# A change to a kernel

A Trainium2 kernel in raw Bass. Each change is traced through the code before it is run; then its result is given, and at the end why.

## The inputs

From the reference program:

~~~python
D_MODEL = 1024
BATCH = 1
SEQ = 2048
DEPTH = 1
DEC_BATCH = 1
DEC_SEQ = 64
PAST_LEN = 128
CHUNK = 64
MIX_WIDTH = D_MODEL
ATTN_WIDTH = MIX_WIDTH // 2
POOL_WIDTH = MIX_WIDTH - ATTN_WIDTH
HEAD_DIM = 64
N_HEADS = ATTN_WIDTH // HEAD_DIM
POOL_WINDOWS = (2, 4, 8, 16)
N_POOL_GROUPS = len(POOL_WINDOWS)
POOL_GROUP = POOL_WIDTH // N_POOL_GROUPS
POOL_HIST = max(POOL_WINDOWS) - 1
Q_BLOCK = 128
EPS = 1e-6
IN_COLS = 4 * ATTN_WIDTH + N_HEADS + 2 * POOL_WIDTH
kernel_name = "fox_pool_hybrid_stream_step"
_drawn_inputs = setup_inputs
def setup_inputs(seed: int = 0) -> dict:
    key = jax.random.key(seed)
    ks = jax.random.split(key, 20)
    f32 = jnp.float32
    D = D_MODEL
    nrm = lambda k, s: jax.random.normal(k, s, f32)
    return {
        "x_prompt": nrm(ks[0], (BATCH, SEQ, D)),
        "x_sample": nrm(ks[1], (DEC_BATCH, DEC_SEQ, D)),
        "c_prompt": nrm(ks[2], (BATCH, D)),
        "c_sample": nrm(ks[3], (DEC_BATCH, D)),
        "cache_k": nrm(ks[4], (DEPTH, DEC_BATCH, PAST_LEN, N_HEADS, HEAD_DIM)),
        "cache_v": nrm(ks[5], (DEPTH, DEC_BATCH, PAST_LEN, N_HEADS, HEAD_DIM)),
        "cache_logf": jax.nn.log_sigmoid(nrm(ks[6], (DEPTH, DEC_BATCH, PAST_LEN, N_HEADS)) + 2.0),
        "state_pool": nrm(ks[7], (DEPTH, DEC_BATCH, POOL_HIST, POOL_WIDTH)),
        "norm_g": 1.0 + 0.05 * nrm(ks[8], (DEPTH, D)),
        "w_ada": 0.3 * D ** -0.5 * nrm(ks[9], (DEPTH, D, 3 * D)),
        "b_ada": 0.02 * nrm(ks[10], (DEPTH, 3 * D)),
        "w_in": D ** -0.5 * nrm(ks[11], (DEPTH, D, IN_COLS)),
        "b_f": 0.1 * nrm(ks[12], (DEPTH, N_HEADS)),
        "w_pool": POOL_GROUP ** -0.5 * nrm(ks[13], (DEPTH, N_POOL_GROUPS, POOL_GROUP, POOL_GROUP)),
        "pool_scale": 1.0 + 0.1 * nrm(ks[14], (DEPTH, POOL_WIDTH)),
        "w_out": MIX_WIDTH ** -0.5 * nrm(ks[15], (DEPTH, MIX_WIDTH, D)),
        "final_g": 1.0 + 0.05 * nrm(ks[16], (D,)),
    }
def setup_inputs(seed=0):
    import zlib
    import numpy as np
    out = dict(_drawn_inputs(seed))
    spreads = {}
    factors = {'cache_k': 8.0, 'cache_v': 8.0, 'cache_logf': 8.0, 'state_pool': 8.0, 'pool_scale': 7.873}
    for name, (base, spread) in spreads.items():
        noise = np.random.default_rng([zlib.crc32(name.encode()), seed]).standard_normal(out[name].shape)
        drawn = base * np.exp(spread * noise) if base else spread * noise
        out[name] = __import__('jax').numpy.asarray(drawn.astype(out[name].dtype))
    for name, factor in factors.items():
        out[name] = (out[name] * factor).astype(out[name].dtype)
    return out
~~~

## The kernel

This version passes the check below. Parts that the changes do not touch are left out, as marked.

~~~python
from contextlib import ExitStack
import concourse.bass as bass
from concourse import mybir
F32 = mybir.dt.float32
F32R = mybir.dt.float32r
BF16 = mybir.dt.bfloat16
ALU = mybir.AluOpType
ACT = mybir.ActivationFunctionType
AX = mybir.AxisListType.X
P = 128
D = 1024
KT = D // P
# ... lines 13 to 15 left out
HEADS = 8
# ... lines 17 to 22 left out
T = SEQ + DEC
TC = T + PAST
NQ = SEQ // P
# ... lines 26 to 34 left out
class Scope(ExitStack):
# ... lines 36 to 38 left out
    def sb(self, name, shape, dt=F32):
        return self.enter_context(self.nc.sbuf_tensor(f"{self.tag}_{name}", shape, dt))
    def ps(self, name, shape, dt=F32):
        return self.enter_context(self.nc.psum_tensor(f"{self.tag}_{name}", shape, dt))
    def sem(self, name):
        return self.enter_context(self.nc.semaphore(f"{self.tag}_{name}"))
# ... lines 45 to 48 left out
        self.n, self.kind, self.g = n, kind, g
# ... lines 50 to 56 left out
class Use:
    def __init__(self, j, slots):
        self.j, self.slot, self.turn = j, j % slots, j // slots
# ... lines 60 to 102 left out
M_USES = uses(lambda kind, x: kind in ("cache", "state", "f_sum", "f_turn", "k_rows", "mix", "tails"), M_RING)
# ... lines 104 to 128 left out
def stage_project(nc, io, keep, dram):
# ... lines 130 to 132 left out
    HALF = A // 2
    V_HALF = ((0, HALF + HEADS), (HALF + HEADS, VC))
    GATE_AT = 3
    with Scope(nc, "prj") as s:
# ... lines 137 to 141 left out
        st = s.sb("st", [P, 6, NT])
# ... lines 143 to 151 left out
        one = s.sb("one", [P, P])
# ... lines 153 to 193 left out
        names = ("rows_in", "const", "turned", "cols_ok", "silu_ok", "m_full", "m_row", "m_col", "ab", "g_in", "gb_in",
                 "g_full", "g_ok", "g_out", "small_in", "w_hi", "w_lo", "sq", "var", "rs", "nr", "xn_ok", "xturn", "hf_ok",
                 "hi_ok", "lo_ok", "v_full", "vf_ok", "vhi_ok", "vlo_ok", "cv_in")
        (rows_in, const, turned, cols_ok, silu_ok, m_full, m_row, m_col, ab, g_in, gb_in,
         g_full, g_ok, g_out, small_in, w_hi, w_lo, sq, var, rs, nr, xn_ok, xturn, hf_ok,
         hi_ok, lo_ok, v_full, vf_ok, vhi_ok, vlo_ok, cv_in) = (s.sem(n) for n in names)
# ... lines 200 to 213 left out
        cols, ident = keep["cols"], keep["ident"]
# ... lines 215 to 221 left out
        pair = sc[:, :].rearrange("p (w k) -> p k w", w=2)
# ... lines 223 to 257 left out
        def k_dst(ch, b, n, count):
            off, _ = k_blocks(ch)[b]
# ... lines 260 to 304 left out
        def _(sp):
# ... lines 306 to 393 left out
        def _(pool):
# ... lines 395 to 410 left out
            for t in range(NT):
                n = rows_of(t)
                pool.wait_ge(hi_ok, t + 1)
                pool.tensor_tensor(hlo[:, :, t * P:t * P + n], hf[:, t % 2, :].rearrange("p (k c) -> p k c", k=KT)[:, :, 0:n],
                                   raw(hhi[:, :, t * P:t * P + n]), ALU.subtract).then_inc(lo_ok, 1)
# ... lines 416 to 420 left out
        def _(pe):
            def turn(t):
# ... lines 423 to 433 left out
            def gate():
                pe.wait_ge(g_in, 64)
                pe.wait_ge(hf_ok, KT * (GATE_AT + 1))
                for n in range(2):
                    for k in range(KT):
                        mm = pe.matmul(xps[GATE_SLOT][0:2, n * 512:(n + 1) * 512], pair[:, k, :], graw[:, k, n * 512:(n + 1) * 512],
                                       start=(k == 0), stop=(k == KT - 1))
                mm.then_inc(g_full, 1)
            def value(t):
                n = rows_of(t)
                pe.wait_ge(lo_ok, t + 1)
# ... lines 445 to 459 left out
            for k in range(KT):
                pe.wait_ge(ada_in[k], 16)
                for n in range(4):
                    mm = pe.matmul(ada[n][0:2, :], pair[:, k, :], slab[:, k, n * 512:(n + 1) * 512],
                                   start=(k == 0), stop=(k == KT - 1))
            mm.then_inc(m_full, 1)
            turn(0)
# ... lines 467 to 470 left out
            turn(1)
            for t in range(NT):
                if t == GATE_AT:
                    gate()
                if t + 2 < NT:
                    turn(t + 2)
                value(t)
# ... lines 478 to 544 left out
        def _(act):
# ... lines 546 to 563 left out
            def norm(t):
# ... lines 565 to 568 left out
                act.activation(xn[0:n, t % 2, :], xt[0:n, t % 2, :], ACT.Copy, scale=st[0:n, 5, t:t + 1]).then_inc(xn_ok, 1)
                load_x(t + 2)
            def high(t):
# ... lines 572 to 575 left out
                act.activation(hhi[:, :, t * P:t * P + n], hf[:, t % 2, :].rearrange("p (k c) -> p k c", k=KT)[:, :, 0:n],
                               ACT.Copy).then_inc(hi_ok, 1)
            def values(t):
                n, b = rows_of(t), v_slot(t)
                if t >= 0:
# ... lines 581 to 584 left out
                    act.activation(v_full_of(t)[0:n], src, ACT.Copy).then_inc(vf_ok, 1)
# ... lines 586 to 590 left out
                for d, x in zip(split_slots(t, True), heads(src)):
                    last = act.activation(d[0:n], x, ACT.Copy)
                last.then_inc(vhi_ok, 1)
            def weights(n):
# ... lines 595 to 597 left out
                act.activation(whi[n % 2][:, :, :], wraw[:, :, :], ACT.Copy).then_inc(wt_hi, 1)
# ... lines 599 to 601 left out
            act.activation(sc[:, :], cols[:, ROW_CP:ROW_CP + 2 * KT], ACT.Silu).then_inc(silu_ok, 1)
# ... lines 603 to 608 left out
            for k in range(KT):
                if k % 4 == 0:
                    act.wait_ge(vw_in[k // 4], 48)
                act.activation(vhi_w[:, k, :], vraw[:, k, :], ACT.Copy).then_inc(w_hi, 1)
            act.wait_ge(m_full, 1)
            for n in range(2):
                act.activation(mrow[:, n * 512:(n + 1) * 512], ada[n][0:2, :], ACT.Copy).then_inc(m_row, 1)
# ... lines 616 to 618 left out
            high(0)
            values(-1)
            for t in range(NT):
                if t + 3 < NT:
                    norm(t + 3)
                if t + 1 < NT:
                    high(t + 1)
# ... lines 626 to 634 left out
            for kind, x in PROJECT_EVENTS:
                if kind == "weights":
                    weights(x)
                elif kind == "chunk":
# ... lines 639 to 649 left out
                    if t.kind == "K":
                        act.activation(of[use.slot][:, 0:x.n], src, ACT.Copy).then_inc(kf_ok, 1)
# ... lines 652 to 659 left out
                    elif t.kind == "U":
                        if x.c == 0 and t.g >= 1:
                            act.wait_ge(d_ok, NP * t.g)
                        for to, a0, n in u_pieces(x.c0, x.n):
                            last = act.activation(u[:, to:to + n], src[:, a0:a0 + n], ACT.Copy)
                        last.then_inc(free_a, 1)
                    if t.split:
                        use = HL_USES[x.i]
                        if use.turn:
                            act.wait_ge(hl_out[use.slot], 32 * use.turn)
                        act.activation(ohi[use.slot][:, 0:x.n], src, ACT.Copy, scale=SCALE if t.kind == "Q" else 1.0).then_inc(split_hi, 1)
                elif kind == "cache":
                    use = HL_USES["cache"]
                    m_wait(act, m_done, ("cache", 0), 1)
                    if use.turn:
                        act.wait_ge(hl_out[use.slot], 32 * use.turn)
                    act.activation(ohi[use.slot][:, :], mps[M_USES["cache", 0].slot][:, :], ACT.Copy).then_inc(z_hi, 1)
                elif kind == "f_turn":
# ... lines 678 to 680 left out
                    act.activation(fhi[:, 0, :], bank[:, 0:P], ACT.Copy).then_inc(f_hi, 1)
                    act.activation(fhi[0:2 * HEADS, 1, :], bank[0:2 * HEADS, P:2 * P], ACT.Copy).then_inc(f_hi, 1)
                elif kind == "z":
                    use, w = HL_USES[x], PARTS[x[1]][1]
                    m_wait(act, m_free, ("mix", x), 1)
                    act.wait_ge(hl_out[use.slot], 32 * use.turn)
                    act.activation(ohi[use.slot][:, 0:w], row[ROW_USES["z", x].slot][:, 0:w], ACT.Copy).then_inc(z_hi, 1)
        @block.vector
        def _(dve):
            def stats(t):
# ... lines 691 to 693 left out
                dve.tensor_scalar(r[1], r[0], 1.0 / D, EPS, ALU.mult, ALU.add).then_inc(var, 1)
# ... lines 695 to 699 left out
                dve.tensor_scalar(r[5], r[4], -0.5, 1.5, ALU.mult, ALU.add).then_inc(nr, 1)
                dve.wait_ge(nr, 3 * t + 2)
                dve.tensor_scalar(r[5], r[5], r[3], None, ALU.mult).then_inc(nr, 1)
            def modulate(t):
# ... lines 704 to 706 left out
                if t >= 2:
                    dve.wait_ge(lo_ok, t - 1)
                src = xps[turn_slot(t)]
                for k in range(KT):
                    dve.tensor_scalar(hf[:, t % 2, k * P:k * P + n], src[:, k * P:k * P + n],
                                      keep["scale"][:, k, which:which + 1], keep["shift"][:, k, which:which + 1],
                                      ALU.mult, ALU.add).then_inc(hf_ok, 1)
            def lows(t):
# ... lines 715 to 717 left out
                if t >= 0:
                    last = dve.tensor_tensor(fx[0:n, :, t], vps[t % 2][0:n, 0, HALF:HALF + HEADS], bfb[0:n, :], ALU.add)
                if t == NT - 1:
                    last.then_inc(f_step, 1)
                for d, x, hi in zip(split_slots(t, False), heads(src), split_slots(t, True)):
                    last = dve.tensor_tensor(d[0:n], x, raw(hi[0:n]), ALU.subtract)
                last.then_inc(vlo_ok, 1)
            def pool_part(g, p):
# ... lines 726 to 741 left out
                while n < win_n:
                    dst = bufs[0]
                    step(dve.tensor_tensor(dst[:, 2 * n - 1:end], src[:, 2 * n - 1:end], src[:, n - 1:end - n], ALU.add))
# ... lines 745 to 762 left out
            dve.tensor_copy(cols[:, :], ada[0][:, 0:NROWS]).then_inc(cols_ok, 1)
            dve.wait_ge(cols_ok, 1)
            dve.tensor_scalar(one_b[:, :], cols[:, ROW_B + KT:ROW_B + 2 * KT], 1.0, None, ALU.add).then_inc(ab, 1)
# ... lines 766 to 778 left out
            dve.tensor_tensor(keep["shift"][:, :, :], cps[:, 0], cols[:, ROW_B:ROW_B + KT].unsqueeze(2).broadcast_to(wide),
                              ALU.add).then_inc(ab, 1)
            dve.tensor_tensor(keep["scale"][:, :, :], cps[:, 1], one_b[:, :].unsqueeze(2).broadcast_to(wide), ALU.add).then_inc(ab, 1)
            dve.wait_ge(ab, 3)
            dve.tensor_tensor(keep["scale"][:, :, :], keep["scale"][:, :, :],
                              cols[:, ROW_G:ROW_G + KT].unsqueeze(2).broadcast_to(wide), ALU.mult).then_inc(ab, 1)
# ... lines 785 to 791 left out
            for t in range(NT):
                if t == GATE_AT:
                    dve.wait_ge(g_full, 1)
                    dve.wait_ge(gb_in, 16)
                    for n in range(2):
                        cs = slice(n * 512, (n + 1) * 512)
                        dve.tensor_tensor(grow[:, cs], xps[GATE_SLOT][0:2, cs], gate_b[:, cs], ALU.add).then_inc(g_ok, 1)
# ... lines 799 to 818 left out
            step(dve.tensor_scalar(q, e, 2.0, None, ALU.add))
# ... lines 820 to 823 left out
            for c in ODD:
                step(dve.scalar_tensor_tensor(out=q, in0=q, scalar=c, in1=sq_, op0=ALU.add, op1=ALU.mult))
            step(dve.scalar_tensor_tensor(out=q, in0=q, scalar=1.0, in1=e, op0=ALU.add, op1=ALU.mult))
            step(dve.scalar_tensor_tensor(out=lf[:, 0:NT, :], in0=q.rearrange("p (h t) -> p t h", t=NT), scalar=-2.0,
                                          in1=mn.rearrange("p (h t) -> p t h", t=NT), op0=ALU.mult, op1=ALU.add))
            for h in range(HEADS):
                last = dve.tensor_tensor_scan(cum[:, 1:NQ, h], one[:, 0:NQ - 1], lf[:, 0:NQ - 1, h], 0.0, ALU.mult, ALU.add)
            last.then_inc(f_ok, 1)
            for kind, x in PROJECT_EVENTS:
# ... lines 833 to 850 left out
                elif kind == "f_turn":
                    bank = mps[M_USES["f_turn", 0].slot]
                    dve.wait_ge(f_hi, 2)
                    for n, ps in ((0, slice(0, P)), (1, slice(0, 2 * HEADS))):
# ... lines 855 to 857 left out
                        last = dve.scalar_tensor_tensor(out=fr[ps, 2, n, :], in0=src, scalar=-1.0, in1=hi, op0=ALU.mult, op1=ALU.add)
                        last.then_inc(m_free if n else f_part, 1)
                elif kind == "k_rows":
# ... lines 861 to 866 left out
                    for b, n, count in k_groups(x):
                        bs = slice(b * P, (b + count) * P)
                        last = dve.tensor_copy(row[use.slot][0:n, bs], mps[M_USES[key].slot][0:n, bs])
                    last.then_inc(m_free, 1)
# ... lines 871 to 880 left out
                elif kind == "z":
# ... lines 882 to 892 left out
                    dve.scalar_tensor_tensor(out=zf, in0=mps[M_USES[key].slot][:, 0:w], scalar=cols[:, ROW_PS + g:ROW_PS + g + 1],
# ... lines 894 to 904 left out
class Step:
    def __init__(self, index, head, groups):
        self.index, self.head, self.groups = index, head, groups
        self.rows = slice(4 * groups[0], 4 * groups[-1] + 4)
        self.pair, self.e = divmod(head, 2)
        self.blocks, self.pieces, self.units, self.outs = [], [], [], []
class Block:
    def __init__(self, step, row, m, q0, w0, k0, n, b, mask0, last):
        self.step, self.row, self.m, self.q0 = step, row, m, q0
        self.w0, self.k0, self.n, self.b = w0, k0, n, b
        self.mask0, self.last = mask0, last
class Piece:
    def __init__(self, step, c, row, m, part, w0, n):
        self.step, self.c, self.row, self.m, self.part, self.w0, self.n = step, c, row, m, part, w0, n
class Unit:
    def __init__(self, step, out, c, tile, w0, keys, q0, width, skip):
        self.step, self.out, self.c, self.tile, self.w0, self.keys = step, out, c, tile, w0, keys
        self.q0, self.width, self.skip, self.n = q0, width, skip, width - skip
        self.dec = tile >= NQ
        self.first = self.last = False
class Out:
    def __init__(self, step, q0, width):
        self.step, self.q0, self.width, self.cols = step, q0, width, slice(q0, q0 + width)
NR = NQ + 1
PIECE = 1024
STEP_GROUPS = ((0, 1), (2,), (3,))
NG = len(STEP_GROUPS)
STEPS = [Step(NG * h + n, h, groups) for h in range(HEADS) for n, groups in enumerate(STEP_GROUPS)]
BLOCKS, PIECES, UNITS, OUTS = [], [], [], []
# ... lines 934 to 941 left out
            3: whole[0:8] + edge + whole[8:12]}[c]
def plan(st):
    for c in st.groups:
        for row in range(4 * c + 3, 4 * c - 1, -1):
            keys = (row + 1) * P
            starts = list(range(0, keys, 512))
            for b, k in enumerate(starts):
                put(BLOCKS, st.blocks, Block(st, row, P, row * P, k, k, min(512, keys - k), b, (row % 4) * P, b == len(starts) - 1))
            for part, k in enumerate(range(0, keys, PIECE)):
                put(PIECES, st.pieces, Piece(st, c, row, P, part, k, min(PIECE, keys - k)))
        if c == 0:
            put(BLOCKS, st.blocks, Block(st, NQ, DEC, SEQ, 0, SEQ, DEC + PAST, 0, 0, True))
            put(PIECES, st.pieces, Piece(st, c, NQ, DEC, 0, 0, DEC + PAST))
    for c in st.groups:
        out = put(OUTS, st.outs, Out(st, 512 * c, 512))
        for kt in key_tiles(c):
            put(UNITS, st.units, Unit(st, out, c, kt, kt * P, P, 512 * c, 512, max(0, kt - 4 * c) * P))
        if c == 0:
            out = put(OUTS, st.outs, Out(st, SEQ, DEC))
            put(UNITS, st.units, Unit(st, out, c, NQ + 1, DEC, PAST, SEQ, DEC, 0))
            put(UNITS, st.units, Unit(st, out, c, NQ, 0, DEC, SEQ, DEC, 0))
    for n, u in enumerate(st.units):
        u.first = n == 0 or st.units[n - 1].out is not u.out
        u.last = n == len(st.units) - 1 or st.units[n + 1].out is not u.out
        if u.last:
            u.out.last_unit = u
for _st in STEPS:
    plan(_st)
class Slice:
    def __init__(self, k):
        self.i = k
W_OUT = [Slice(k) for k in range(KT)]
S_RING, T_RING, W_RING, O_RING = 3, 3, 6, 2
LAST_PIECE = {u.i: max(p.i for p in u.step.pieces if p.c == u.c and (p.row == NQ) == u.dec and p.w0 <= u.w0) for u in UNITS}
# ... lines 976 to 988 stand in the diff
    def arrived(self, x, c):
        return 6000 * c if x.step.head == 0 else 0
    def ready(self, engine, kind, x):
        at = self.at
# ... lines 993 to 999 stand in the diff
            return max(at("score", x.i), at("turn", STEPS[x.step.index - 2].units[-1].i) if x.step.index >= 2 else 0)
        if kind == "high":
            return max(at("turn", x.i), at("value", x.i - W_RING))
# ... lines 1003 to 1013 stand in the diff
            return at("w_high", x.i)
        return at("exp", x.pieces[-1].i)
    def cost(self, engine, kind, x):
        if kind == "turn":
            return 90 * (1 if x.dec else 4 - x.skip // P) + 20, 200
# ... lines 1019 to 1033 stand in the diff
        for _ in range(todo):
            best = None
            for (engine, kind), table in tables.items():
                n = self.next.get((engine, kind), 0)
                if n < len(table):
                    begin = max(self.free[engine], self.ready(engine, kind, table[n]))
                    key = (begin, self.PRIORITY[engine].index(kind))
                    if best is None or key < best[0]:
                        best = (key, engine, kind, table[n])
            (begin, _), engine, kind, x = best
            cost, latency = self.cost(engine, kind, x)
            self.free[engine] = begin + cost
            if engine == "PE":
                self.short = kind == "turn" or (kind == "score" and x.last)
            name = "copied" if (engine, kind) == ("DVE", "score") else kind
            self.end[name, x.index if kind == "den" else x.i] = begin + cost + latency
            self.next[engine, kind] = self.next.get((engine, kind), 0) + 1
            self.order[engine].append((kind, x))
        return self.order
ORDER = Plan().run()
def stage_finish(nc, io, keep, dram):
    KQ = DH + 4
    NB, NU, NO = len(BLOCKS), len(UNITS), len(OUTS)
    with Scope(nc, "att") as s:
        with Scope(nc, "raw") as a:
            o_raw = a.sb("w", [P, KT, D])
        with Scope(nc, "olo") as a:
            o_lo = a.sb("w", [P, KT, D], F32R)
        qa, qb, ka, kb = [None] * 2, [None] * 2, [None] * 2, [None] * 2
        for e in range(2):
            if e == 1:
                with Scope(nc, "ohi") as a:
                    o_hi = a.sb("w", [P, KT, D], F32R)
            qa[e] = s.sb(f"qa{e}", [P, T], F32R)
            qb[e] = s.sb(f"qb{e}", [KQ, T], F32R)
            ka[e] = s.sb(f"ka{e}", [P, TC], F32R)
            kb[e] = s.sb(f"kb{e}", [KQ, TC], F32R)
        with Scope(nc, "gat") as a:
            gate = a.sb("gate", [P, 2, D])
            st_ = a.sb("st", [P, 6, NT])
        vt = [s.sb(f"vt{e}", [P, NQ + 2, P], F32R) for e in range(2)]
        SIZES = (4 * 512 + 4 * 1024 + DEC + PAST, 4 * 1536, 4 * SEQ)
        ARENA = SIZES[0] + SIZES[2]
        with Scope(nc, "zin") as a:
            zh = [a.sb(f"zh{n}", [P, KT, P], F32R) for n in range(2)]
            zl = [a.sb(f"zl{n}", [P, KT, P], F32R) for n in range(2)]
            xr = a.sb("xr", [P, 2, D])
            a.sb("gap", [P, ARENA - SIZES[2] - 6 * D])
            y = a.sb("y", [P, 2, D])
            o = a.sb("o", [P, 2, D])
            fg = a.sb("fg", [P, D])
            junk = a.sb("junk", [P, D], BF16)
        wts = s.sb("wts", [P, ARENA])
        whi = [s.sb(f"whi{n}", [P, 512], F32R) for n in range(W_RING)]
        wlo = [s.sb(f"wlo{n}", [P, 512], F32R) for n in range(W_RING)]
        top = s.sb("top", [P, 2, NR, 4])
        nm = s.sb("nm", [P, 2, NR])
        den = s.sb("den", [P, 2, NR, 2])
        rec = s.sb("rec", [P, 2, NR])
        tmp = s.sb("tmp", [P, 2, 512])
        att = s.sb("att", [P, T])
        rb = [s.sb(f"rb{n}", [P, 512]) for n in range(2)]
        ag = [s.sb(f"ag{n}", [P, 512]) for n in range(2)]
        zhi = [s.sb(f"zhi{n}", [P, 512], F32R) for n in range(2)]
        zlo = [s.sb(f"zlo{n}", [P, 512], F32R) for n in range(2)]
        sps = [s.ps(f"sps{n}", [P, 512]) for n in range(S_RING)]
        tps = [s.ps(f"tps{n}", [P, 512]) for n in range(T_RING)]
# ... lines 1101 to 1109 stand in the diff
        NS, NRD = 5, NG + 1
        q0_in = [s.sem(f"q0_in{c}") for c in range(4)]
        v0_in = [s.sem(f"v0_in{c}") for c in range(4)]
        names = ("w_in", "w_hi", "w_lo", "p_in", "fg_in", "full0", "full1", "yg", "yr", "sq", "var", "rs", "nr", "o_ok")
        w_in, w_hi, w_lo, p_in, fg_in, full0, full1, yg, yr, sq, var, rs, nr, o_ok = (s.sem(f"f_{n}") for n in names)
        z_in = [s.sem(f"z_in{n}") for n in range(2)]
        x_in = [s.sem(f"x_in{n}") for n in range(2)]
        y_out = [s.sem(f"y_out{n}") for n in range(2)]
        full_h = (full0, full1)
        acc = [[sps[0], sps[1]], [tps[0], tps[1]]]
        W = [P] * NQ + [DEC]
        wv = io["w_out"][0].rearrange("(k p) n -> p k n", p=P)
        LAST = NS * (PAIRS - 1)
        FIRST_ROWS = [next(b.i for b in BLOCKS if b.row // 4 == c) for c in range(4)]
        FIRST_UNITS = [next(u.i for u in UNITS if u.c == c) for c in range(4)]
        block = s.enter_context(nc.Block())
        def halves(e):
            return (slice(0, DH), slice(DH, P)) if e == 0 else (slice(DH, P), slice(0, DH))
        def weights(st, row, w0, n):
            at = {0: 512 * row, 1: 4 * 512 + (row % 4) * 1024, 2: (row % 4) * 1536, 3: (row % 4) * 2048, 4: 4 * 512 + 4 * 1024}[row // 4]
            at += ARENA - SIZES[st.index % NG] if st.index % 2 else 0
            return wts[0:DEC if row == NQ else P, at + w0:at + w0 + n]
        def rows_done(st):
            return sum(sum(b.last for b in x.blocks) for x in STEPS[:st.index + 1])
        def gates(out):
            return NS * out.step.pair + out.i % NS
        def load_qk(sp, h):
            pair, e = divmod(h, 2)
            lo, hi = e * DH, (e + 1) * DH
            q, k = dram["q"], dram["k"]
            for dst, src in ((qa[e][0:DH, :], q[pair, 0, lo:hi, :]), (qa[e][DH:P, :], q[pair, 1, lo:hi, :]),
                             (ka[e][0:DH, :], k[pair, 0, lo:hi, :]), (ka[e][DH:P, :], k[pair, 0, lo:hi, :]),
                             (qb[e][0:DH, :], q[pair, 0, lo:hi, :]), (kb[e][0:DH, :], k[pair, 1, lo:hi, :]),
                             (qb[e][DH:KQ, 0:SEQ], dram["fqp"][:, h, :]), (qb[e][DH:KQ, SEQ:T], dram["fqd"][:, h, :]),
                             (kb[e][DH:KQ, 0:SEQ], dram["fkp"][:, h, :]), (kb[e][DH:KQ, SEQ:TC], dram["fkd"][:, h, :])):
# ... lines 1145 to 1168 left out
        def recs(st):
            return 16 * sum(len(x.groups) + (0 in x.groups) - (1 in x.groups) for x in STEPS[:st.index + 1] if x.e == st.e)
# ... lines 1171 to 1177 left out
        def gate_in(sp, st):
            sp.wait_ge(rd_out[0], 16 * NRD * (st.pair + 1))
            sp.wait_ge(rd_out[1], recs(st))
            for out in st.outs:
                n = gates(out)
                if n >= 2:
                    sp.wait_ge(g_lo, n - 1)
                sp.dma_start(ag[n % 2][:, 0:out.width], dram["ag"][st.pair, :, out.cols]).then_inc(rb_in[n % 2], 16)
                for e in range(2):
                    sp.dma_start(rb[n % 2][halves(e)[0], 0:out.width],
                                 dram["rden"][2 * st.pair + e, out.cols].partition_broadcast(DH)).then_inc(rb_in[n % 2], 16)
                if n >= 1:
                    gate_out(sp, n - 1)
        def gate_out(sp, n):
            out = [x for x in OUTS if x.step.e == 1][n]
            sp.wait_ge(g_lo, n + 1)
            for part, z in enumerate((zhi, zlo)):
                sp.dma_start(dram["z"][part, out.step.pair, :, out.cols], raw(z[n % 2][:, 0:out.width])).then_inc(z_out[n % 2], 16)
        def z_gate(t):
            order = [out.q0 for out in OUTS if out.step.pair == PAIRS - 1 and out.step.e == 1]
# ... lines 1198 to 1209 left out
        def _(sp):
# ... lines 1211 to 1217 left out
            for st in STEPS:
                if st is STEPS[-1]:
                    sp.wait_ge(t_full, STEPS[-2].units[-1].i + 1)
# ... lines 1221 to 1223 left out
                at = st.index % NG
                if at == NG - 1 and st.head + 2 < HEADS:
                    sp.wait_ge(s_full, st.blocks[-1].i + 1)
                    load_qk(sp, st.head + 2)
                elif at == NG - 1 and st.head + 2 == HEADS:
                    sp.wait_ge(s_full, st.blocks[-1].i + 1)
# ... lines 1230 to 1232 left out
                elif at == 0 and st.head >= 1:
                    sp.wait_ge(val_ok, STEPS[st.index - 1].units[-1].i + 1)
# ... lines 1235 to 1241 left out
            sp.wait_ge(t_full, NU)
            sp.dma_start(fg[:, :], io["final_g"].partition_broadcast(P)).then_inc(fg_in, 16)
            for t in range(2, len(W)):
                load_token(sp, t)
                if t == 3:
                    gate_out(sp, NS * PAIRS - 1)
            for n in range(2):
                sp.wait_ge(z_out[n], 32 * (NS * PAIRS // 2))
        @block.tensor
        def _(pe):
            for kind, x in ORDER["PE"]:
                st = x.step
                h, e = st.head, st.e
                if kind == "score":
                    if h == 0 and x.i in FIRST_ROWS:
                        c = FIRST_ROWS.index(x.i)
                        pe.wait_ge(q0_in[c], 16 * (16 if c == 0 else 8))
                    elif h >= 1 and x is STEPS[NG * h].blocks[0]:
                        pe.wait_ge(qk_in[e], QK * (h // 2 + e))
                    if x.i >= S_RING:
                        pe.wait_ge(s_free, x.i - S_RING + 1)
                    bank = sps[x.i % S_RING]
                    q, k = slice(x.q0, x.q0 + x.m), slice(x.k0, x.k0 + x.n)
                    pe.matmul(bank[0:x.m, 0:x.n], qa[e][:, q], ka[e][:, k], start=True, stop=False)
                    mm = pe.matmul(bank[0:x.m, 0:x.n], qb[e][:, q], kb[e][:, k], start=False, stop=not x.last)
                    if x.last:
                        mm = pe.matmul(bank[0:x.m, x.mask0:x.mask0 + x.m], keep["identb"][0:x.m, 0:x.m],
                                       keep["mask"][0:x.m, 0:x.m], start=False, stop=True)
                    mm.then_inc(s_full, 1)
                elif kind == "turn":
                    need = max(p.i for p in st.pieces if p.c == x.c and (p.row == NQ) == x.dec and p.w0 <= x.w0)
                    pe.wait_ge(exp_ok, need + 1)
                    if x.i >= T_RING:
                        pe.wait_ge(lo_ok, x.i - T_RING + 1)
                    bank = tps[x.i % T_RING]
                    if x.dec:
                        mm = pe.transpose(bank[0:x.keys, 0:DEC], weights(st, NQ, x.w0, x.keys), keep["ident"][0:DEC, 0:DEC])
                    else:
                        for t in range(x.skip // P, 4):
                            mm = pe.transpose(bank[:, t * P:(t + 1) * P], weights(st, 4 * x.c + t, x.w0, P),
                                              keep["ident"][:, :])
                    mm.then_inc(t_full, 1)
                elif kind == "value":
                    if h == 0 and x.i in FIRST_UNITS:
                        c = FIRST_UNITS.index(x.i)
                        pe.wait_ge(v0_in[c], 16 * (3 if c == 0 else 1))
# ... lines 1288 to 1294 stand in the diff
                    for part in (whi, wlo):
                        mm = pe.matmul(bank[:, x.skip:x.width], vt[e][0:x.keys, x.tile, :],
                                       part[b][0:x.keys, x.skip:x.width],
                                       start=(x.first and part is whi), stop=(x.last and part is wlo))
                    mm.then_inc(val_ok, 1)
            pe.wait_ge(s_free, NB)
            pe.wait_ge(lo_ok, NU)
            for t, n in enumerate(W):
                b = t % 2
                pe.wait_ge(z_in[b], 32 * (t // 2 + 1))
                if t >= 2:
                    pe.wait_ge(yg, 2 * (t - 1))
                turns = [(k, (0, 1)) for k in range(KT)] if t < len(W) - 1 else [(k, (m,)) for m in range(2) for k in range(KT)]
                for k, halves_ in turns:
                    if t == 0:
                        pe.wait_ge(w_lo, k + 1)
                    for m in halves_:
                        cols = slice(m * 512, (m + 1) * 512)
                        out = acc[b][m][0:n, :]
                        pe.matmul(out, zh[b][:, k, 0:n], o_hi[:, k, cols], start=(k == 0), stop=False)
                        pe.matmul(out, zh[b][:, k, 0:n], o_lo[:, k, cols], start=False, stop=False)
                        mm = pe.matmul(out, zl[b][:, k, 0:n], o_hi[:, k, cols], start=False, stop=(k == KT - 1))
                        if k == KT - 1:
                            mm.then_inc(full_h[m], 1)
        @block.scalar
        def _(act):
            load_first(act, 0, 1)
            for kind, x in ORDER["ACT"]:
                if kind == "w_high":
                    act.wait_ge(s_full, NB)
                    act.wait_ge(w_in, 32)
                    act.activation(o_hi[:, x.i, :], o_raw[:, x.i, :], ACT.Copy).then_inc(w_hi, 1)
                    continue
                st = x.step
                e = st.e
                if kind == "exp":
                    act.wait_ge(row_ok, rows_done(st) - sum(b.last for b in st.blocks) + 1
                                + [b.row for b in st.blocks if b.last].index(x.row))
                    if x.i == st.pieces[0].i and st.index >= 2 * NG:
                        act.wait_ge(rec_ok, st.index - 2 * NG + 1)
                    w = weights(st, x.row, x.w0, x.n)
                    act.activation(w, w, ACT.Exp, bias=nm[0:x.m, e, x.row:x.row + 1],
                                   accum_out=den[0:x.m, e, x.row, x.part:x.part + 1]).then_inc(exp_ok, 1)
                elif kind == "high":
                    act.wait_ge(t_full, x.i + 1)
                    if x.i >= W_RING:
                        act.wait_ge(val_ok, x.i - W_RING + 1)
                    act.activation(whi[x.i % W_RING][0:x.keys, x.skip:x.width], tps[x.i % T_RING][0:x.keys, x.skip:x.width],
                                   ACT.Copy).then_inc(hi_ok, 1)
                elif kind == "out":
                    b = x.i % O_RING
                    main, low = halves(e)
# ... lines 1347 to 1353 stand in the diff
                if t >= 1:
                    act.wait_ge(sq, t)
                act.activation(junk[0:n, :], y[0:n, b, :], ACT.Square, accum_out=st_[0:n, 0, t:t + 1]).then_inc(sq, 1)
                act.wait_ge(var, 2 * t + 2)
                act.activation(st_[0:n, 3, t:t + 1], st_[0:n, 2, t:t + 1], ACT.Sqrt).then_inc(rs, 1)
                act.wait_ge(o_ok, t + 1)
                dst = io["y_prompt"][0, t * P:t * P + n, :] if t < NQ else io["y_sample"][0]
                act.dma_start(dst, o[0:n, b, :]).then_inc(y_out[b], 16)
            for n in range(2):
                act.wait_ge(y_out[n], 16 * len(W[n::2]))
        @block.vector
        def _(dve):
            for kind, x in ORDER["DVE"]:
                if kind == "w_low":
                    dve.wait_ge(w_hi, x.i + 1)
                    dve.tensor_tensor(o_lo[:, x.i, :], o_raw[:, x.i, :], raw(o_hi[:, x.i, :]), ALU.subtract).then_inc(w_lo, 1)
                    continue
                st = x.step if kind != "den" else x
                e = st.e
                if kind == "score":
                    dve.wait_ge(s_full, x.i + 1)
                    if x is st.blocks[0] and st.index >= 2:
                        dve.wait_ge(t_full, STEPS[st.index - 2].units[-1].i + 1)
                    dve.tensor_scalar(weights(st, x.row, x.w0, x.n), sps[x.i % S_RING][0:x.m, 0:x.n],
                                      1.0, None, ALU.mult, ALU.max,
                                      accum_out=top[0:x.m, e, x.row, x.b:x.b + 1]).then_inc(s_free, 1)
                    if x.last:
                        dve.wait_ge(s_free, x.i + 1)
                        dve.tensor_reduce(nm[0:x.m, e, x.row:x.row + 1], top[0:x.m, e, x.row, 0:x.b + 1], AX, ALU.max,
                                          negate=True).then_inc(row_ok, 1)
                elif kind == "low":
                    b = x.i % W_RING
# ... lines 1386 to 1399 stand in the diff
                    if x.index % NG == 0 and x.head >= 2:
                        dve.wait_ge(rd_out[e], 16 * NRD * (x.head // 2))
                    if x.index % NG >= 1:
                        dve.tensor_tensor(den[:, e, r, 0], den[:, e, r, 0], den[:, e, r, 1], ALU.add).then_inc(den_sum, 1)
                        dve.wait_ge(den_sum, 2 * x.head + x.index % NG)
                    else:
                        dve.reciprocal(rec[0:DEC, e, NQ:NR], den[0:DEC, e, NQ:NR, 0])
                    dve.reciprocal(rec[:, e, r], den[:, e, r, 0]).then_inc(rec_ok, 1)
            dve.wait_ge(p_in, 32)
            for t, n in enumerate(W):
                b = t % 2
                which = 0 if t < NQ else 1
                for m in range(2):
                    cols = slice(m * 512, (m + 1) * 512)
                    dve.wait_ge(full_h[m], t + 1)
                    dve.tensor_tensor(y[0:n, b, cols], acc[b][m][0:n, :], gate[0:n, which, cols], ALU.mult).then_inc(yg, 1)
                dve.wait_ge(x_in[b], 16 * (t // 2 + 1))
                for m in range(2):
                    cols = slice(m * 512, (m + 1) * 512)
                    dve.wait_ge(yg, 2 * t + m + 1)
                    dve.tensor_tensor(y[0:n, b, cols], y[0:n, b, cols], xr[0:n, b, cols], ALU.add).then_inc(yr, 1)
                r = [st_[0:n, i, t:t + 1] for i in range(6)]
                dve.wait_ge(sq, t + 1)
                dve.tensor_scalar(r[1], r[0], 1.0 / D, EPS, ALU.mult, ALU.add).then_inc(var, 1)
                dve.wait_ge(var, 2 * t + 1)
                dve.reciprocal(r[2], r[1]).then_inc(var, 1)
                dve.wait_ge(rs, t + 1)
                dve.tensor_scalar(r[4], r[3], r[3], r[1], ALU.mult, ALU.mult).then_inc(nr, 1)
                dve.wait_ge(nr, 3 * t + 1)
                dve.tensor_scalar(r[5], r[4], -0.5, 1.5, ALU.mult, ALU.add).then_inc(nr, 1)
                dve.wait_ge(nr, 3 * t + 2)
                dve.tensor_scalar(r[4], r[5], r[3], None, ALU.mult).then_inc(nr, 1)
                dve.wait_ge(nr, 3 * t + 3)
                if t == 0:
                    dve.wait_ge(fg_in, 16)
                if t >= 2:
                    dve.wait_ge(y_out[b], 16 * (t // 2))
                dve.scalar_tensor_tensor(out=o[0:n, b, :], in0=y[0:n, b, :], scalar=r[4], in1=fg[0:n, :],
# ... lines 1438 to 1454 stand in the diff
                pool.tensor_tensor(r, a, att[:, cols], ALU.mult).then_inc(g_z, 1)
                pool.wait_ge(g_hi, n + 1)
                pool.wait_ge(g_z, n + 1)
                pool.tensor_tensor(lo, r, raw(hi), ALU.subtract).then_inc(g_lo, 1)
_IN = ["x_prompt", "x_sample", "c_prompt", "c_sample", "cache_k", "cache_v", "cache_logf", "state_pool",
       "norm_g", "w_ada", "b_ada", "w_in", "b_f", "w_pool", "pool_scale", "w_out", "final_g"]
_OUT = [("y_prompt", (1, SEQ, D)), ("y_sample", (1, DEC, D)),
        ("k_prompt", (1, 1, SEQ, HEADS, DH)), ("v_prompt", (1, 1, SEQ, HEADS, DH)), ("logf_prompt", (1, 1, SEQ, HEADS)),
        ("pool_prompt", (1, 1, HIST, A)),
        ("k_sample", (1, 1, DEC, HEADS, DH)), ("v_sample", (1, 1, DEC, HEADS, DH)), ("logf_sample", (1, 1, DEC, HEADS)),
        ("pool_sample", (1, 1, HIST, A))]
_SCRATCH = {"v": [NQ + 2, P, HEADS * P], "k": [PAIRS, 2, P, TC], "q": [PAIRS, 2, P, T], "ag": [PAIRS, P, T],
            "fqp": [4, HEADS, SEQ], "fqd": [4, HEADS, DEC], "fkp": [4, HEADS, SEQ], "fkd": [4, HEADS, DEC + PAST],
            "gate": [2, D], "z": [2, KT, P, T], "rden": [HEADS, T]}
def build(nc, io):
    dram = {n: nc.dram_tensor(f"scratch_{n}", s, F32, kind="Internal").ap() for n, s in _SCRATCH.items()}
    with Scope(nc, "keep") as s:
        keep = {
            "ident": s.sb("ident", [P, P]), "identb": s.sb("identb", [P, P], BF16), "mask": s.sb("mask", [P, P], BF16),
            "cols": s.sb("cols", [P, NROWS]),
            "shift": s.sb("shift", [P, KT, 2]), "scale": s.sb("scale", [P, KT, 2]),
        }
        stage_project(nc, io, keep, dram)
        stage_finish(nc, io, keep, dram)
def kernel(**inputs):
    import concourse.bacc as bacc
    import numpy as np
    from concourse.bass_utils import run_bass_kernel_spmd
    nc = bacc.Bacc("TRN2", target_bir_lowering=False, num_devices=1)
    arrays, io = {}, {}
    for name in _IN:
        a = np.ascontiguousarray(inputs[name])
        arrays[f"in_{name}"] = a
        io[name] = nc.dram_tensor(f"in_{name}", a.shape, mybir.dt.from_np(a.dtype), kind="ExternalInput").ap()
# ... lines 1489 to 1492 left out
    return tuple(r.results[0][f"out_{name}"] for name, _ in _OUT)
~~~

## The check

Each version is built for the chip and then run in the instruction-level simulator with its race detector on. The run must end, and the outputs must be finite and agree with the reference within bounds. A version can fail by a data race, a semaphore race, a deadlock, NaN or inf, wrong values, a read of memory that it has not written, or a refusal by the build. The simulator fills memory that was never written with NaN and refuses most reads of bytes that still belong to an earlier tile.

## Change 1, to the kernel above

~~~diff
--- before.py
+++ after.py
@@ -976,13 +976,13 @@
 ROW_END = {(b.step.index, b.row): b.i for b in BLOCKS if b.last}
 NEVER = 1 << 40
 class Plan:
-    PRIORITY = {"PE": ("turn", "score", "value"), "ACT": ("out", "high", "exp", "w_high"), "DVE": ("low", "add", "score", "den", "w_low")}
+    PRIORITY = {"PE": ("turn", "score", "value"), "ACT": ("out", "high", "exp", "w_high"), "DVE": ("low", "score", "den", "w_low")}
     def __init__(self):
         self.end, self.next = {}, {}
         self.free = {"PE": 0, "ACT": 0, "DVE": 0}
         self.order = {"PE": [], "ACT": [], "DVE": []}
         self.short = False
-        self.tables = {"turn": UNITS, "value": UNITS, "high": UNITS, "low": UNITS, "out": OUTS, "add": OUTS, "exp": PIECES, "den": STEPS,
+        self.tables = {"turn": UNITS, "value": UNITS, "high": UNITS, "low": UNITS, "out": OUTS, "exp": PIECES, "den": STEPS,
                        "w_high": W_OUT, "w_low": W_OUT}
     def at(self, what, i):
         return self.end.get((what, i), NEVER) if i >= 0 else 0
@@ -993,7 +993,7 @@
         if kind == "turn":
             return max(at("exp", LAST_PIECE[x.i]), at("low", x.i - T_RING))
         if kind == "value":
-            return max(at("low", x.i), at("add", x.out.i - O_RING) if x.first else 0, self.arrived(x, x.c))
+            return max(at("low", x.i), at("out", x.out.i - O_RING) if x.first else 0, self.arrived(x, x.c))
         if kind == "score" and engine == "PE":
             return max(at("copied", x.i - S_RING), self.arrived(x, 0 if x.row == NQ else x.row // 4))
         if kind == "score":
@@ -1003,11 +1003,9 @@
         if kind == "exp":
             return at("copied", ROW_END[x.step.index, x.row])
         if kind == "out":
-            return max(at("value", x.last_unit.i), at("add", x.i - O_RING))
+            return at("value", x.last_unit.i)
         if kind == "low":
             return at("high", x.i)
-        if kind == "add":
-            return at("out", x.i)
         if kind == "w_high":
             return at("score", BLOCKS[-1].i)
         if kind == "w_low":
@@ -1019,15 +1017,17 @@
         if kind == "value" or (kind == "score" and engine == "PE"):
             mask = 50 if kind == "score" and x.last else 0
             return 24 + 6 * x.n // 7 + mask + (80 if self.short else 0), 200
-        if kind in ("high", "out"):
-            return 75 + 83 * (x.n if kind == "high" else x.width) // 100, 170
+        if kind == "high":
+            return 75 + 83 * x.n // 100, 170
+        if kind == "out":
+            return 2 * (75 + 83 * x.width // 100), 170
         if kind == "exp":
             return 275 + 83 * x.n // 100, 170
         if kind in ("w_high", "w_low"):
             return (930 if kind == "w_high" else 1130), 150
         if kind == "den":
             return 300, 130
-        return (165 if kind == "score" and x.last else 65) + 207 * (x.width if kind == "add" else x.n) // 200, 130
+        return (165 if kind == "score" and x.last else 65) + 207 * x.n // 200, 130
     def run(self):
         tables = {(e, k): self.tables.get(k, BLOCKS) for e, kinds in self.PRIORITY.items() for k in kinds}
         todo = sum(len(t) for t in tables.values())
@@ -1101,9 +1101,9 @@
         ops = [s.ps(f"ops{n}", [P, 512]) for n in range(O_RING)]
         qk_in = [s.sem(f"qk_in{e}") for e in range(2)]
         v_in = [s.sem(f"v_in{e}") for e in range(2)]
-        names = ("s_full", "s_free", "row_ok", "exp_ok", "t_full", "hi_ok", "lo_ok", "val_ok", "low_out", "out_ok",
+        names = ("s_full", "s_free", "row_ok", "exp_ok", "t_full", "hi_ok", "lo_ok", "val_ok", "o_free", "out_ok",
                  "den_sum", "rec_ok", "g_mul", "g_hi", "g_z", "g_lo")
-        (s_full, s_free, row_ok, exp_ok, t_full, hi_ok, lo_ok, val_ok, low_out, out_ok,
+        (s_full, s_free, row_ok, exp_ok, t_full, hi_ok, lo_ok, val_ok, o_free, out_ok,
          den_sum, rec_ok, g_mul, g_hi, g_z, g_lo) = (s.sem(n) for n in names)
         rd_out, rb_in, z_out = ([s.sem(f"{n}{e}") for e in range(2)] for n in ("rd_out", "rb_in", "z_out"))
         QK, V = 16 * 10, 16 * 3
@@ -1288,7 +1288,7 @@
                     elif h >= 1 and x is STEPS[NG * h].units[0]:
                         pe.wait_ge(v_in[e], V * (h // 2 + e))
                     if x.first and x.out.i >= O_RING:
-                        pe.wait_ge(out_ok, x.out.i - O_RING + 1)
+                        pe.wait_ge(o_free, 2 * (x.out.i - O_RING + 1))
                     pe.wait_ge(lo_ok, x.i + 1)
                     bank = ops[x.out.i % O_RING]
                     b = x.i % W_RING
@@ -1347,7 +1347,10 @@
                     act.wait_ge(val_ok, x.last_unit.i + 1)
                     if x.i >= O_RING:
                         act.wait_ge(out_ok, x.i - O_RING + 1)
-                    act.activation(tmp[main, b, 0:x.width], ops[b][low, 0:x.width], ACT.Copy).then_inc(low_out, 1)
+                    act.activation(tmp[main, b, 0:x.width], ops[b][low, 0:x.width], ACT.Copy).then_inc(o_free, 1)
+                    if st.pair >= 1:
+                        act.wait_ge(g_lo, gates(x) - NS + 1)
+                    act.activation(att[main, x.cols], ops[b][main, 0:x.width], ACT.Copy).then_inc(o_free, 1)
             for t, n in enumerate(W):
                 b = t % 2
                 act.wait_ge(yr, 2 * (t + 1))
@@ -1386,14 +1389,6 @@
                     dve.wait_ge(hi_ok, x.i + 1)
                     dve.tensor_tensor(wlo[b][0:x.keys, x.skip:x.width], tps[x.i % T_RING][0:x.keys, x.skip:x.width],
                                       raw(whi[b][0:x.keys, x.skip:x.width]), ALU.subtract).then_inc(lo_ok, 1)
-                elif kind == "add":
-                    b = x.i % O_RING
-                    main, _ = halves(e)
-                    dve.wait_ge(low_out, x.i + 1)
-                    if st.pair >= 1:
-                        dve.wait_ge(g_lo, gates(x) - NS + 1)
-                    dve.tensor_tensor(att[main, x.cols], ops[b][main, 0:x.width], tmp[main, b, 0:x.width],
-                                      ALU.add).then_inc(out_ok, 1)
                 elif kind == "den":
                     r = x.rows
                     dve.wait_ge(exp_ok, x.pieces[-1].i + 1)
@@ -1438,17 +1433,30 @@
                                          op0=ALU.mult, op1=ALU.mult).then_inc(o_ok, 1)
         @block.gpsimd
         def _(pool):
+            def add(out):
+                main, _ = halves(out.step.e)
+                done = NS * (out.step.pair if out.step.e == 0 else 0) + (gates(out) if out.step.e == 1 else 0)
+                if done >= 1:
+                    pool.wait_ge(g_lo, done)
+                if out.i >= 1:
+                    pool.wait_ge(out_ok, out.i)
+                if out.step.e == 1:
+                    pool.wait_ge(g_mul, gates(out) + 1)
+                pool.wait_ge(o_free, 2 * (out.i + 1))
+                pool.tensor_tensor(att[main, out.cols], att[main, out.cols], tmp[main, out.i % O_RING, 0:out.width],
+                                   ALU.add).then_inc(out_ok, 1)
             for out in OUTS:
                 if out.step.e == 0:
+                    add(out)
                     continue
-                pair, cols = out.step.pair, out.cols
+                cols = out.cols
                 n = gates(out)
                 hi, lo = zhi[n % 2][:, 0:out.width], zlo[n % 2][:, 0:out.width]
                 a, r = ag[n % 2][:, 0:out.width], rb[n % 2][:, 0:out.width]
                 pool.wait_ge(rb_in[n % 2], 48 * (n // 2 + 1))
                 pool.tensor_tensor(a, a, r, ALU.mult).then_inc(g_mul, 1)
+                add(out)
                 pool.wait_ge(out_ok, out.i + 1)
-                pool.wait_ge(g_mul, n + 1)
                 if n >= 2:
                     pool.wait_ge(z_out[n % 2], 32 * (n // 2))
                 pool.tensor_tensor(hi, a, att[:, cols], ALU.mult).then_inc(g_hi, 1)
~~~

### Trace

1. The hunks in order:
- `Plan` loses kind `add`. `value` now follows `at("out", i - O_RING)`, `out` costs two activations, and the DVE fallthrough cost drops its `add` branch.
- Semaphore `low_out` becomes `o_free`.
- PE waits for `o_free` at `2 * (i - 1)` before reusing `ops[i % 2]`.
- ACT copies the low half of `ops[b]` to `tmp` and the main half to `att`, with one `o_free` increment each.
- The DVE `add` branch goes, with its `low_out` and `g_lo` waits.
- Pool gains `add(out)`, which sums `att += tmp` and increments `out_ok`. The `g_mul` wait moves into `add`.

2. Plan completeness. `self.tables` has no `add`, and neither has `PRIORITY["DVE"]`. `ready` returns for `out` before the final return. No reader asks for `at("add", ...)` any more. `todo` is the sum over the remaining tables, so `run` has a ready candidate each trip, since `value(i)` follows `out(i-2)` and `out(i)` follows `value`. `2 * (75 + 83 * width // 100)` only affects order.

3. Operand legality. Pool reads `att[main]` and `tmp[main, slot]`, both SBUF F32 on the same partitions: 0:64 for e = 0 and 64:128 for e = 1. It touches no PSUM, which the Trainium skill's PSUM page forbids to GpSimd. ACT now reads `ops[b][main]` and writes SBUF, and ScalarE may read PSUM. Shapes match: `x.cols` spans `out.width`, either 512 or 64.

4. PSUM reuse. For out 0 and out 1 PE has no wait. For out 2, `o_free >= 2` means both copies of out 0. For out 39, `o_free >= 76` means the copies of outs 0 to 37. ACT is the only incrementer and is FIFO, so no increment of a later out can stand in for a missing one. Both ACT reads come after `val_ok >= last_unit.i + 1`. Bank `ops[b]` therefore never has PE and ACT on it together, and DVE has left it.

5. `tmp` reuse. Out 2 writes slot 0 after `out_ok >= 1`, so add 0 has finished reading. Out 7 waits for `out_ok >= 6`, which is add 5, also slot 1. `out_ok` comes only from Pool adds, each waiting `out_ok >= out.i` on its predecessor. The count thus names a prefix.

6. Does Pool read `att` or `tmp` before ACT has written them? Add 0 waits `o_free >= 2` and add 12 waits `o_free >= 26`; each covers both copies of its own out. The first read is of finite, written bytes under the same names. Adding main to low gives the same sum as `ops + tmp`.

7. Does the new ACT write to `att` overwrite data still used by gating? Each pair has five outs per head. Out 10 (pair 1, e = 0, position 0) has `gates = 5`, and the wait is `g_lo >= 1`. That is gate 0, which read `att[:, cols]` at the same columns. Out 15 (e = 1) has the same wait and writes the other half. Out 39 has `gates = 19` and waits for `g_lo >= 15`, which is gate 14, the same position in pair 2. `lo` follows `g_hi >= n + 1` and `g_z >= n + 1`, so both readers of `att` have finished by then. Pool's earlier add to that half also precedes that gate through `out_ok >= out.i + 1`. In pair 0 there is no earlier user.

8. Pool against Pool. The Trainium skill's GPSIMD page warns that consecutive Pool instructions are no barrier between cores. The in-place sum is followed by `pool.wait_ge(out_ok, out.i + 1)` before `hi` and `r` read `att`. `a` is multiplied with `g_mul`, and `add` waits `g_mul >= gates + 1` before the gate reads `a`; for gate 0 that is 1, for gate 19 it is 20. Removing the later `g_mul` wait therefore loses nothing, because `add` always runs between the two for e = 1. The `done` waits are for prior gates: out 5 has 0, out 6 has 1, out 10 has 5, out 39 has 19. Each is met by gates already issued.

9. The new coupling. ACT out j waits for add j - 2, and for e = 1 the add stands behind `pool.wait_ge(rb_in[n % 2], 48 * (n // 2 + 1))`. That needs `gate_in`, the `rden` write and DVE `den` of that same step. Can this close a circle?
- Step (0,1) of head 1 has outs 5, 6, 7. Out 7 waits for add 5, which needs `rec_ok` of that step. `den` needs `exp_ok` for the last piece, which is in c = 1. Out 7 is the c = 1 out, and its units required those pieces, so every exp of the step is ahead of out 7 on ACT.
- Out 8 needs add 6, of the same earlier step. Out 9 needs add 7. Out 11 needs add 9, whose step's exps also precede it.

10. The circle could still close through DVE if `den` were placed behind a `low` whose `high` stands after out 7 on ACT. In the plan `den` is ready at the last exp, while out 7 needs turn, high, low and value after it. `den` ranks below `low` and `score` on ties, so it can slip by several entries. First scores of step k also wait for turns of step k - 2, which gives DVE gaps. The order cannot be computed fully by hand, so this stays a small residual.

11. Does SP hold `gate_in` back? In the helper, gate n waits `g_lo >= n - 1`, and `gate_out(n - 1)` waits `g_lo >= n`: only earlier gates. For loads 0, 1, 2 of head 1, load 2 comes after `gate_out(0)`, which needs add of out 5, which needs only load 0. At `at == 0` SP waits for the previous step's last value; at `at == 2` it waits for that head's last score. Neither requires a later out. `z_out[n % 2]` at n = 6 needs z DMAs 0, 2 and 4; `gate_out(4)` is issued while gate 5 is loaded, hence before gate 6. The call site of `gate_in` lies in left-out lines; the printed waits show no circle.

12. Tail. PE waits for `s_free >= NB` and `lo_ok >= NU` before `acc` reuses `sps` and `tps`. `ops` is not reused. `y`, `o` and `junk` alias `wts`, not `att` or `tmp`, so the deleted DVE branch protected none of them. Final z output still goes through `g_lo`.

13. Weighing. Data orders close with exact counts. The riskiest new access is the ACT write of `att[main, x.cols]` in pairs 1 to 3, closed by `act.wait_ge(g_lo, gates(x) - NS + 1)`. The remaining doubt is a hang through ACT, Pool, SP and `den`, which the printed order makes unlikely. The forecast is a pass.

Verdict before the run: it passes the check (chance of passing: 76 in 100).

### Result

The version passed the check. It also gave the right result on a Trainium2 chip.

## Why change 1 passed

A near version failed with a data race:

~~~text
RaceCondition: Serialization hazard (Pool instruction with Q7 core 4 reading SBUF partitions 64-79 then Pool instruction with Q7 core 0 reading SBUF partitions 64-79): the earlier instruction is Pool instruction #120 and engine Pool is only synchronized with Pool instructions through #118 when the current instruction issues; two Q7 cores both reading, or both writing, the same 16 SBUF partitions at the same time can corrupt data and hang the Pool engine (seen on trn2 hardware). Make the Pool engine wait for the earlier instruction's completion before it issues the current one.
Earlier instruction:
[cut]
~~~

From that version to this one:

~~~diff
--- before.py
+++ after.py
@@ -1436,4 +1436,11 @@
             def add(out):
                 main, _ = halves(out.step.e)
+                done = NS * (out.step.pair if out.step.e == 0 else 0) + (gates(out) if out.step.e == 1 else 0)
+                if done >= 1:
+                    pool.wait_ge(g_lo, done)
+                if out.i >= 1:
+                    pool.wait_ge(out_ok, out.i)
+                if out.step.e == 1:
+                    pool.wait_ge(g_mul, gates(out) + 1)
                 pool.wait_ge(o_free, 2 * (out.i + 1))
                 pool.tensor_tensor(att[main, out.cols], att[main, out.cols], tmp[main, out.i % O_RING, 0:out.width],
@@ -1451,5 +1458,4 @@
                 add(out)
                 pool.wait_ge(out_ok, out.i + 1)
-                pool.wait_ge(g_mul, n + 1)
                 if n >= 2:
                     pool.wait_ge(z_out[n % 2], 32 * (n // 2))
~~~

The place most easily broken is Pool's own order. For e = 1 `main` is partitions 64 to 127, so in `add` core 0 serves 64 to 79. In the full-width multiply `a, a, r` the operand starts at 0, so core 4 serves 64 to 79. Two cores then read the same 16 partitions, though the instructions touch different buffers. The rule comes from the message; the start-partition count is a settled fact.

The near version issued `add` after only `pool.wait_ge(o_free, ...)`. Through ACT's own `out_ok` wait that count covers adds up to `out.i - 2`, but it says nothing about the multiply just issued. Its message has Pool instruction #120 with core 4, then core 0, with Pool synchronized only through #118. The pair is not named by source line. Likely it is the multiply followed by the e = 1 `add`.

Here `pool.wait_ge(g_mul, gates(out) + 1)` sits before the sum: 1 for gate 0, 20 for gate 19. `pool.wait_ge(g_lo, done)` covers the previous gate's full-width instructions, since `lo` itself waited for `hi` and `r`. After the sum, `pool.wait_ge(out_ok, out.i + 1)` guards the return to start 0. In the near version the `g_mul` wait came only after `add`.

The trace in hindsight. The forecast was right. Step 8 decided it: it found the `g_mul` wait before `add`, the `out_ok` wait after it and the `done` counts 0, 1, 5 and 19, all of which recount correctly. It justified them by data order and by cores running ahead. Step 3 had the two starts, 0 and 64, but no step asked which core serves partitions 64 to 79 in each instruction, so the riskiest point was closed without being named; step 13 placed it on ACT's write of `att`. Step 10 rested on an estimated schedule and step 11 partly on the left-out call of `gate_in`; the passing run and the chip run settle the doubt about a hang.

To carry over. When a partial-partition instruction is added to Pool between full-width ones, count the Q7 cores from each operand's start partition, and check for a completion wait on both sides even where the buffers differ.
